# A change to a kernel

A Trainium2 kernel in Tile. Each change is traced through the code before it is run; then its result is given, and at the end why.

## The reference

~~~python
import numpy as np
def setup_inputs():
    m, k, n = 4096, 4096, 4096
    return {
        "a": np.random.randn(m, k).astype(np.float32),
        "b": np.random.randn(k, n).astype(np.float32),
        "bias": np.random.randn(n).astype(np.float32),
    }
def reference(a: np.ndarray, b: np.ndarray, bias: np.ndarray) -> np.ndarray:
    return np.tanh(np.matmul(a, b) + bias)
import numpy as _np_drawn
_drawn = setup_inputs
def setup_inputs():
    _np_drawn.random.seed(43460892)
    return _drawn()
~~~

## The kernel

This version passes the check below.

~~~python
from contextlib import ExitStack
import concourse.bass as bass
import concourse.tile as tile
from concourse import mybir
from concourse._compat import with_exitstack
from concourse.bass import ds
P = 128
QP = 32
NB = 512
NCW = 2 * NB
T = 16
TB = 4
TP = T // 2
fp32 = mybir.dt.float32
fp16 = mybir.dt.float16
ADD = mybir.AluOpType.add
SUB = mybir.AluOpType.subtract
MUL = mybir.AluOpType.mult
TANH = mybir.ActivationFunctionType.Tanh
COPY = mybir.ActivationFunctionType.Copy
PRODUCTS = {
    0: ("m2", "s2", "b11"),
    2: ("m5", "s5", "b22"),
    4: ("m3", "a11", "d3"),
    5: ("m1", "s1", "d1"),
    6: ("m4", "a22", "d4"),
    8: ("m6", "s6", "e6"),
    10: ("m7", "s7", "e7"),
}
SLOTS = 7
QUADS = ("a11", "a12", "a21", "a22")
@with_exitstack
def kernel_body(
    ctx: ExitStack,
    tc: tile.TileContext,
    a: bass.AP,
    b: bass.AP,
    bias: bass.AP,
    out: bass.AP,
):
    nc = tc.nc
    M, K = a.shape
    K2, N = b.shape
    assert (M, K, K2, N) == (4096, 4096, 4096, 4096)
    NC = N // NCW
    NP = M // (2 * P)
    KQ = K // 4
    singles = ctx.enter_context(tc.tile_pool(name="singles", bufs=1))
    bops = ctx.enter_context(tc.tile_pool(name="bops", bufs=1))
    quads = ctx.enter_context(tc.tile_pool(name="quads", bufs=2))
    sums = ctx.enter_context(tc.tile_pool(name="sums", bufs=3))
    wide = ctx.enter_context(tc.tile_pool(name="wide", bufs=8))
    temps = ctx.enter_context(tc.tile_pool(name="temps", bufs=2))
    outs = ctx.enter_context(tc.tile_pool(name="outs", bufs=3))
    psum = ctx.enter_context(tc.tile_pool(name="psum", bufs=1, space=bass.MemoryType.PSUM))
    dram = ctx.enter_context(tc.tile_pool(name="dram", bufs=1, space=bass.MemoryType.DRAM))
    ctx.enter_context(tc.manual_schedule())
    def tt(out_, in0, in1, op):
        nc.vector.tensor_tensor(out=out_, in0=in0, in1=in1, op=op)
    zeros = singles.tile([P, NB], fp16, name="zeros")
    bias_bc = singles.tile([P, NCW], fp32, name="bias_bc")
    scratch = [dram.tile([P, 4, T, P], fp16, name=f"scratch_{i}") for i in range(NP)]
    nc.vector.memset(zeros, 0.0)
    banks = [psum.tile([P, NB], fp32, name=f"ps_{i}", tag=f"ps_{i}") for i in range(8)]
    for ps in banks:
        nc.tensor.matmul(ps, zeros[:, :P], zeros, start=True, stop=True)
    def bank(n, s, what):
        two = items[n][2] is not None
        if what == "z":
            return banks[4 + 2 * (n % 2) + (s if two else 0)]
        return banks[(0 if what == "d" else 2) + (s if two else n % 2)]
    items = []
    for c in range(NC):
        order = list(range(NP)) if c % 2 == 0 else list(range(NP - 1, -1, -1))
        duo = tuple(order[:2])
        items += [(c, duo, 0, c > 0), (c, duo, 1, c > 0)]
        items += [(c, (i,), None, False) for i in order[2:-2]]
        duo = tuple(reversed(order[-2:]))
        if c < NC - 1:
            items += [(c, duo, 0, False), (c, duo, 1, False)]
        else:
            items += [(c, (i,), None, False) for i in order[-2:]]
    per = len(items) // NC
    early = {0, 1, *range(3, NP - 2, 2), NP - 2, NP - 1}
    def again(n):
        return items[n][3]
    def stays(n):
        return n + 2 < len(items) and items[n + 2][3]
    def natural(n):
        c, pairs, part, _ = items[n]
        return not again(n) and (c == 0 or (c == 1 and pairs[0] not in early))
    def kept(n):
        c, pairs, part, _ = items[n]
        return natural(n) and (c == 1 or pairs[0] in early)
    nat, aset = {}, {}
    def load_nat(n, r):
        c, pairs, part, _ = items[n]
        for u in range(2):
            if part is None:
                tl = wide.tile([P, 2, KQ], fp16, name="nat", tag="wide")
                for q in (0, 2, 1, 3):
                    src = a[ds((2 * pairs[0] + r) * P + u * 2 * QP, 2 * QP), ds(q * KQ, KQ)]
                    nc.gpsimd.dma_start(
                        out=tl[ds(q * QP, QP), :, :],
                        in_=src.rearrange("(mb p) k -> p mb k", p=QP),
                    )
            else:
                tl = wide.tile([P, 4, 2, TP * QP], fp16, name="nat", tag="wide")
                for q in (0, 2, 1, 3):
                    for h in range(2):
                        k0 = q * KQ + h * T * QP + part * TP * QP
                        src = a[ds((2 * pairs[u] + r) * P, P), ds(k0, TP * QP)]
                        nc.gpsimd.dma_start(
                            out=tl[ds(q * QP, QP), :, h, :],
                            in_=src.rearrange("(mb p) k -> p mb k", p=QP),
                        )
            nat[n, r, u] = tl
    def quad(n, name):
        if name not in aset[n]:
            aset[n][name] = quads.tile([P, T, P], fp16, name=name, tag=name)
        return aset[n][name]
    def turn(n, name, u):
        c, pairs, part, _ = items[n]
        r, h = int(name[1]) - 1, int(name[2]) - 1
        if part is None:
            src = nat[n, r, u][:, :, ds(h * T * QP, T * QP)]
            dst = quad(n, name)[:, :, ds(u * 2 * QP, 2 * QP)]
        else:
            src = nat[n, r, u][:, :, h, :]
            dst = quad(n, name)[:, ds(u * TP, TP), :]
        nc.vector.transpose(
            dst.rearrange("P t (mb p) -> P mb t p", p=QP),
            src.rearrange("P mb (t x) -> P mb t x", x=QP),
        )
    def stored(n, name):
        c, pairs, part, _ = items[n]
        i = QUADS.index(name)
        if part is None:
            return [(quad(n, name), scratch[pairs[0]][:, i, :, :])]
        return [
            (quad(n, name)[:, ds(s * TP, TP), :], scratch[p][:, i, ds(part * TP, TP), :])
            for s, p in enumerate(pairs)
        ]
    def keep(n, name):
        if kept(n):
            for here, there in stored(n, name):
                nc.sync.dma_start(out=there, in_=here)
    def fetch(n, name):
        for here, there in stored(n, name):
            nc.sync.dma_start(out=here, in_=there)
    def asum(n, name):
        s = aset[n]
        x, y = {
            "s2": ("a21", "a22"), "s5": ("a12", "a11"), "s1": ("a22", "a11"),
            "s6": ("a21", "a11"), "s7": ("a22", "a12"),
        }[name]
        over = {"s6": "a21", "s7": "a12"}.get(name)
        if over is None or stays(n):
            s[name] = sums.tile([P, T, P], fp16, name=name, tag="sum")
        else:
            s[name] = s[over]
        tt(s[name], s[x], s[y], SUB)
    bop, raw = {}, {}
    def new_bop(name, blk):
        bop[name, blk] = bops.tile([P, TB, NB], fp16, name=f"{name}_{blk}", tag=f"{name}_{blk}")
        return bop[name, blk]
    def load_b(dst, c, blk, h, j):
        for q in (0, 2, 1, 3):
            k0 = q * KQ + h * T * QP + blk * TB * QP
            src = b[ds(k0, TB * QP), ds(c * NCW + j * NB, NB)]
            nc.gpsimd.dma_start(
                out=dst[ds(q * QP, QP)], in_=src.rearrange("(t x) n -> x t n", x=QP)
            )
    def load_raw(name, c, blk):
        raw[name, blk] = wide.tile([P, TB, NB], fp16, name=name, tag="wide")
        load_b(raw[name, blk], c, blk, *((0, 1) if name == "b12" else (1, 0)))
    def load_op(name, c, blk):
        load_b(new_bop(name, blk), c, blk, *((0, 0) if name == "b11" else (1, 1)))
    def bsum(name, blk):
        x, y, op = {
            "d3": ("b12", "b22", ADD), "d1": ("b11", "b22", SUB), "d4": ("b11", "b21", ADD),
            "e6": ("b11", "b12", ADD), "e7": ("b21", "b22", ADD),
        }[name]
        x, y = (bop[i, blk] if (i, blk) in bop else raw[i, blk] for i in (x, y))
        tt(new_bop(name, blk), x, y, op)
    def load_bias(c):
        src = bias[ds(c * NCW, NCW)]
        nc.sync.dma_start(
            out=bias_bc, in_=bass.AP(tensor=src.tensor, offset=src.offset, ap=[[0, P], *src.ap])
        )
    state, asides = {}, {}
    def product(n, what, left, right):
        c, pairs, part, _ = items[n]
        for s, pair in enumerate(pairs):
            st = state.setdefault((n, s), {})
            where = {"m2": "z", "m5": "z", "m1": "z", "m7": "z", "m3": "c", "m4": "d", "m6": "v"}[what]
            st[where] = bank(n, s, where)
            ts_ = range(T) if part is None else range(TP)
            for i, t in enumerate(ts_):
                at = aset[n][left][:, t + s * TP, :]
                tb = t if part is None else part * TP + t
                bt = bop[right, tb // TB][:, tb % TB, :]
                nc.tensor.matmul(
                    st[where], at, bt,
                    start=what == "m2" and i == 0, stop=i == len(ts_) - 1,
                    skip_group_check=True,
                )
            after(n, s, what, st)
    def store(o, pair, r, c, j):
        nc.sync.dma_start(
            out=out[ds((2 * pair + r) * P, P), ds(c * NCW + j * NB, NB)], in_=o
        )
    def new_out():
        return outs.tile([P, NB], fp32, name="o", tag="o")
    def result(src, *where):
        o = new_out()
        nc.scalar.activation(o, src, TANH)
        store(o, *where)
    def after(n, s, what, st):
        c, pairs, part, _ = items[n]
        pair = pairs[s]
        first, last = part in (None, 0), part in (None, 1)
        if what == "m2":
            add21 = bias_bc[:, :NB] if first else asides[pair][0]
            add12 = bias_bc[:, NB:] if first else asides[pair][1]
            st["d"] = bank(n, s, "d")
            tt(st["d"], st["z"], add21, ADD)
            st["s"] = temps.tile([P, NB], fp32, name="s", tag="sc")
            tt(st["s"], st["z"], add12, SUB)
        elif what == "m5":
            st["c"] = bank(n, s, "c")
            tt(st["c"], st["z"], st["s"], SUB)
        elif what == "m3":
            if last:
                st["cs"] = temps.tile([P, NB], fp32, name="cs", tag="sc")
                nc.scalar.copy(st["cs"], st["c"])
                if not first:
                    tt(st["cs"], st["cs"], asides[pair][2], ADD)
                result(st["c"], pair, 0, c, 1)
            else:
                asides[pair] = [
                    tl[:, i]
                    for tl in (wide.tile([P, 2, NB], fp32, name="aside", tag="wide") for _ in range(2))
                    for i in range(2)
                ]
                nc.scalar.copy(asides[pair][1], st["c"])
        elif what == "m1":
            if last:
                st["v"] = bank(n, s, "v")
                tt(st["v"], st["cs"], st["z"], SUB)
            else:
                st["v"] = bank(n, s, "v")
                nc.scalar.activation(st["v"], st["z"], COPY, scale=-1.0)
        elif what == "m4":
            if last:
                st["ds"] = temps.tile([P, NB], fp32, name="ds", tag="ds")
                nc.scalar.copy(st["ds"], st["d"])
                if not first:
                    tt(st["ds"], st["ds"], asides[pair][3], ADD)
                result(st["d"], pair, 1, c, 0)
            else:
                nc.scalar.copy(asides[pair][0], st["d"])
        elif what == "m6":
            if last:
                result(st["v"], pair, 1, c, 1)
            else:
                nc.scalar.copy(asides[pair][2], st["v"])
        else:
            if last:
                o = new_out()
                tt(o, st["ds"], st["z"], SUB)
                nc.scalar.activation(o, o, TANH)
                store(o, pair, 0, c, 0)
            else:
                nc.scalar.activation(asides[pair][3], st["z"], COPY, scale=-1.0)
    work = {}
    def at_slot(slot, f, *args):
        work.setdefault(slot, []).append((f, args))
    def prepare(n):
        s0 = SLOTS * (n - 1)
        if again(n):
            at_slot(s0, lambda: aset[n].update((i, aset[n - 2][i]) for i in QUADS))
        elif natural(n):
            at_slot(s0 - 7, load_nat, n, 1)
            at_slot(s0 - 4, load_nat, n, 0)
            for name, at in (("a22", (0, 0)), ("a21", (2, 2)), ("a11", (3, 4)), ("a12", (5, 5))):
                for u in range(2):
                    at_slot(s0 + at[u], turn, n, name, u)
                at_slot(s0 + at[1], keep, n, name)
        else:
            for name, at in (("a22", 0), ("a21", 1), ("a11", 2), ("a12", 4)):
                at_slot(s0 + at, fetch, n, name)
        late = stays(n)
        at_slot(s0 + 4, asum, n, "s2")
        at_slot(s0 + 6, asum, n, "s5")
        at_slot(s0 + 9, asum, n, "s1")
        at_slot(s0 + (12 if late else 8), asum, n, "s6")
        at_slot(s0 + (15 if late else 13), asum, n, "s7")
    def change(c, part, n):
        s0 = SLOTS * n
        blks = (2 * part, 2 * part + 1)
        for i, blk in enumerate(blks):
            at_slot(s0 + 1, load_op, "b11", c, blk)
            at_slot(s0 + 3, load_op, "b22", c, blk)
            at_slot(s0 + (4 if part else -3), load_raw, "b12", c, blk)
            at_slot(s0 + (8 if part else -2), load_raw, "b21", c, blk)
            at_slot(s0 + 8 + i, bsum, "d3", blk)
            at_slot(s0 + 9 + i, bsum, "e6", blk)
            at_slot(s0 + 11 + i, bsum, "d1", blk)
            at_slot(s0 + 12 + i, bsum, "d4", blk)
            at_slot(s0 + 13 + i, bsum, "e7", blk)
    for n in range(len(items)):
        aset[n] = {}
        prepare(n)
    for c in range(NC):
        change(c, 0, per * c - 2)
        change(c, 1, per * c - 1)
        at_slot(SLOTS * (per * c - 1) + 3, load_bias, c)
    for slot in range(min(work), SLOTS * len(items) + 4):
        for f, args in work.get(slot, ()):
            f(*args)
        for pos, p in PRODUCTS.items():
            n, r = divmod(slot - pos, SLOTS)
            if r == 0 and 0 <= n < len(items):
                product(n, *p)
_INS = ['a', 'b', 'bias']
_OUTS = [((4096, 4096), 'float32')]
def kernel(**inputs):
    import numpy as _np
    import concourse.bacc as _bacc
    import concourse.tile as _tile
    from concourse import mybir as _mybir
    from concourse.bass_utils import run_bass_kernel_spmd as _run
    nc = _bacc.Bacc("TRN2", target_bir_lowering=False, num_devices=1)
    arrays, args = {}, []
    for name in _INS:
        a = _np.ascontiguousarray(inputs[name])
        if a.dtype.kind in "iu":
            a = a.astype(_np.int64)
        arrays[f"in_{name}_dram"] = a
        args.append(nc.dram_tensor(f"in_{name}_dram", a.shape, _mybir.dt.from_np(a.dtype), kind="ExternalInput").ap())
    for i, (shape, dtype) in enumerate(_OUTS):
        dt = _mybir.dt.from_np(_np.dtype(dtype))
        args.append(nc.dram_tensor(f"out_{i}_dram", shape, dt, kind="ExternalOutput").ap())
    with _tile.TileContext(nc) as tc:
        kernel_body(tc, *args)
    r = _run(nc, [arrays], core_ids=[0])
    got = tuple(r.results[0][f"out_{i}_dram"] for i in range(len(_OUTS)))
    return got[0]
~~~

## The check

Each version is built for the chip and then run in the instruction-level simulator with its race detector on. The run must end, and the outputs must be finite and agree with the reference within bounds. A version can fail by a data race, a semaphore race, a deadlock, NaN or inf, wrong values, a read of memory that it has not written, or a refusal by the build. The simulator fills memory that was never written with NaN and refuses most reads of bytes that still belong to an earlier tile. Tile gives a tile its slot at its first write; tiles of one tag take their slots in the order in which the code first writes them, while other ready work may be reordered; a deadlock over slots is found when the kernel is built.

## Change 1, to the kernel above

~~~diff
--- before.py
+++ after.py
@@ -11,8 +11,11 @@
 T = 16
 TB = 4
 TP = T // 2
+PLAIN = 3
+WARM = 8
 fp32 = mybir.dt.float32
 fp16 = mybir.dt.float16
+bf16 = mybir.dt.bfloat16
 ADD = mybir.AluOpType.add
 SUB = mybir.AluOpType.subtract
 MUL = mybir.AluOpType.mult
@@ -27,8 +30,12 @@
     8: ("m6", "s6", "e6"),
     10: ("m7", "s7", "e7"),
 }
+FIRST = {0: 0, 2: 6, 4: 2, 5: 4, 6: 5, 8: 8, 10: 10}
 SLOTS = 7
 QUADS = ("a11", "a12", "a21", "a22")
+ORDER = "ABCCBAABCCBAABCCBAABCCBA"
+ROWS = {"A": (0, 1), "B": (2, 3), "C": (4, 5)}
+CTILES = (("e7_2", "e6_2"), ("e7_3", "e6_3"))
 @with_exitstack
 def kernel_body(
     ctx: ExitStack,
@@ -58,12 +65,8 @@
     def tt(out_, in0, in1, op):
         nc.vector.tensor_tensor(out=out_, in0=in0, in1=in1, op=op)
     zeros = singles.tile([P, NB], fp16, name="zeros")
-    bias_bc = singles.tile([P, NCW], fp32, name="bias_bc")
+    ident = singles.tile([P, P], fp16, name="ident")
     scratch = [dram.tile([P, 4, T, P], fp16, name=f"scratch_{i}") for i in range(NP)]
-    nc.vector.memset(zeros, 0.0)
-    banks = [psum.tile([P, NB], fp32, name=f"ps_{i}", tag=f"ps_{i}") for i in range(8)]
-    for ps in banks:
-        nc.tensor.matmul(ps, zeros[:, :P], zeros, start=True, stop=True)
     def bank(n, s, what):
         two = items[n][2] is not None
         if what == "z":
@@ -73,15 +76,15 @@
     for c in range(NC):
         order = list(range(NP)) if c % 2 == 0 else list(range(NP - 1, -1, -1))
         duo = tuple(order[:2])
-        items += [(c, duo, 0, c > 0), (c, duo, 1, c > 0)]
-        items += [(c, (i,), None, False) for i in order[2:-2]]
+        if c > 0:
+            items += [(c, duo, 0, True), (c, duo, 1, True)]
+        items += [(c, (i,), None, False) for i in order[2 if c else PLAIN:-2]]
         duo = tuple(reversed(order[-2:]))
         if c < NC - 1:
             items += [(c, duo, 0, False), (c, duo, 1, False)]
         else:
             items += [(c, (i,), None, False) for i in order[-2:]]
-    per = len(items) // NC
-    early = {0, 1, *range(3, NP - 2, 2), NP - 2, NP - 1}
+    early = {*range(5, NP - 2, 2), NP - 2, NP - 1}
     def again(n):
         return items[n][3]
     def stays(n):
@@ -105,33 +108,40 @@
                         in_=src.rearrange("(mb p) k -> p mb k", p=QP),
                     )
             else:
-                tl = wide.tile([P, 4, 2, TP * QP], fp16, name="nat", tag="wide")
+                tl = wide.tile([P, 4, KQ // 2], fp16, name="nat", tag="wide")
                 for q in (0, 2, 1, 3):
-                    for h in range(2):
-                        k0 = q * KQ + h * T * QP + part * TP * QP
-                        src = a[ds((2 * pairs[u] + r) * P, P), ds(k0, TP * QP)]
-                        nc.gpsimd.dma_start(
-                            out=tl[ds(q * QP, QP), :, h, :],
-                            in_=src.rearrange("(mb p) k -> p mb k", p=QP),
-                        )
+                    src = a[ds((2 * pairs[u] + r) * P, P), ds(q * KQ + part * KQ // 2, KQ // 2)]
+                    nc.gpsimd.dma_start(
+                        out=tl[ds(q * QP, QP), :, :],
+                        in_=src.rearrange("(mb p) k -> p mb k", p=QP),
+                    )
             nat[n, r, u] = tl
     def quad(n, name):
         if name not in aset[n]:
             aset[n][name] = quads.tile([P, T, P], fp16, name=name, tag=name)
         return aset[n][name]
+    def transpose(dst, src, lowest):
+        nb = src.shape[2]
+        split = [(0, nb, "P mb b (t x) -> P mb b t x")]
+        if lowest:
+            split = [(0, 1, "P mb b (x t) -> P mb b t x"), (1, nb - 1, split[0][2])]
+        for b0, n, order in split:
+            if n:
+                nc.vector.transpose(
+                    dst[:, ds(b0 * TB, n * TB), :].rearrange(
+                        "P (b t) (mb p) -> P mb b t p", t=TB, p=QP
+                    ),
+                    src[:, :, ds(b0, n), :].rearrange(order, t=TB),
+                )
     def turn(n, name, u):
         c, pairs, part, _ = items[n]
         r, h = int(name[1]) - 1, int(name[2]) - 1
+        src = nat[n, r, u].rearrange("P mb (b h k) -> P mb b h k", h=2, k=TB * QP)[:, :, :, h, :]
         if part is None:
-            src = nat[n, r, u][:, :, ds(h * T * QP, T * QP)]
             dst = quad(n, name)[:, :, ds(u * 2 * QP, 2 * QP)]
         else:
-            src = nat[n, r, u][:, :, h, :]
             dst = quad(n, name)[:, ds(u * TP, TP), :]
-        nc.vector.transpose(
-            dst.rearrange("P t (mb p) -> P mb t p", p=QP),
-            src.rearrange("P mb (t x) -> P mb t x", x=QP),
-        )
+        transpose(dst, src, h == 0 and not part)
     def stored(n, name):
         c, pairs, part, _ = items[n]
         i = QUADS.index(name)
@@ -161,16 +171,21 @@
             s[name] = s[over]
         tt(s[name], s[x], s[y], SUB)
     bop, raw = {}, {}
+    side = bops.tile([P, TB, NCW], fp16, name="side", tag="side")
     def new_bop(name, blk):
-        bop[name, blk] = bops.tile([P, TB, NB], fp16, name=f"{name}_{blk}", tag=f"{name}_{blk}")
+        if blk == 0 and name in ("b11", "e6"):
+            bop[name, blk] = side[:, :, ds(0 if name == "b11" else NB, NB)]
+        else:
+            bop[name, blk] = bops.tile([P, TB, NB], fp16, name=f"{name}_{blk}", tag=f"{name}_{blk}")
         return bop[name, blk]
     def load_b(dst, c, blk, h, j):
+        off = b.offset + (2 * blk + h) * TB * QP * N + c * NCW + j * NB
+        dx, dt = (1, QP) if h or blk else (TB, 1)
         for q in (0, 2, 1, 3):
-            k0 = q * KQ + h * T * QP + blk * TB * QP
-            src = b[ds(k0, TB * QP), ds(c * NCW + j * NB, NB)]
-            nc.gpsimd.dma_start(
-                out=dst[ds(q * QP, QP)], in_=src.rearrange("(t x) n -> x t n", x=QP)
-            )
+            src = bass.AP(
+                tensor=b.tensor, offset=off + q * KQ * N, ap=[[dx * N, QP], [dt * N, TB], [1, NB]]
+            )
+            nc.gpsimd.dma_start(out=dst[ds(q * QP, QP)], in_=src)
     def load_raw(name, c, blk):
         raw[name, blk] = wide.tile([P, TB, NB], fp16, name=name, tag="wide")
         load_b(raw[name, blk], c, blk, *((0, 1) if name == "b12" else (1, 0)))
@@ -183,12 +198,60 @@
         }[name]
         x, y = (bop[i, blk] if (i, blk) in bop else raw[i, blk] for i in (x, y))
         tt(new_bop(name, blk), x, y, op)
+    bias_bc = singles.tile([P, NCW], fp32, name="bias_bc")
     def load_bias(c):
         src = bias[ds(c * NCW, NCW)]
         nc.sync.dma_start(
             out=bias_bc, in_=bass.AP(tensor=src.tensor, offset=src.offset, ap=[[0, P], *src.ap])
         )
+    def bias_parts():
+        x = bops.tile([2 * QP, 2, NB], fp32, name="x", tag="d1_1")
+        parts = bops.tile([2 * QP, 3, NB], bf16, name="parts", tag="d4_1")
+        pick = bops.tile([2 * QP, 2, P], bf16, name="pick", tag="e6_1")
+        nc.vector.memset(zeros, 0.0)
+        nc.vector.memset(ident, 1.0)
+        nc.vector.memset(x[:, 0], 0.0)
+        for j in range(2):
+            nc.scalar.dma_start(out=x[ds(j * QP, 1), 0], in_=bias[ds(j * NB, NB)].unsqueeze(0))
+        nc.vector.memset(pick, 0.0)
+        for j in range(2):
+            nc.vector.memset(pick[ds(j * QP, 1), j], 1.0)
+        return x, parts, pick
+    def split_bias(i, x, parts, pick):
+        if i == 0:
+            nc.vector.tensor_scalar(
+                out=parts[:, 0], in0=x[:, 0], scalar1=3e38, scalar2=-3e38,
+                op0=mybir.AluOpType.min, op1=mybir.AluOpType.max,
+            )
+            tt(x[:, 1], x[:, 0], parts[:, 0], SUB)
+        else:
+            nc.vector.tensor_copy(parts[:, 1], x[:, 1])
+            tt(parts[:, 2], x[:, 1], parts[:, 1], SUB)
+    def spread_bias(x, parts, pick):
+        for j in range(2):
+            ps = psum.tile([P, NB], fp32, name="spread", tag=f"ps_{1 + j}")
+            for i in range(3):
+                nc.tensor.matmul(ps, pick[:, j], parts[:, i], start=i == 0, stop=i == 2)
+            nc.scalar.copy(bias_bc[:, ds(j * NB, NB)], ps)
     state, asides = {}, {}
+    def last_product(n, left, right):
+        c, (pair,), part, _ = items[n]
+        st = state[n, 0]
+        halves = (
+            (st["v"], ds(0, NB // 2), nc.sync), (st["w"], ds(NB // 2, NB // 2), nc.scalar)
+        )
+        for to, half, queue in halves:
+            for t in range(T):
+                nc.tensor.matmul(
+                    to[:, half], aset[n][left][:, t, :], bop[right, t // TB][:, t % TB, half],
+                    start=False, stop=t == T - 1, skip_group_check=True,
+                )
+            o = new_out()
+            nc.scalar.activation(o[:, half], to[:, half], TANH)
+            queue.dma_start(
+                out=out[ds((2 * pair + 1) * P, P), ds(c * NCW + NB + half.start, NB // 2)],
+                in_=o[:, half],
+            )
     def product(n, what, left, right):
         c, pairs, part, _ = items[n]
         for s, pair in enumerate(pairs):
@@ -247,7 +310,12 @@
         elif what == "m1":
             if last:
                 st["v"] = bank(n, s, "v")
-                tt(st["v"], st["cs"], st["z"], SUB)
+                if n < len(items) - 1:
+                    tt(st["v"], st["cs"], st["z"], SUB)
+                else:
+                    st["w"] = bank(n - 1, s, "z")
+                    for to, half in ((st["v"], ds(0, NB // 2)), (st["w"], ds(NB // 2, NB // 2))):
+                        tt(to[:, half], st["cs"][:, half], st["z"][:, half], SUB)
             else:
                 st["v"] = bank(n, s, "v")
                 nc.scalar.activation(st["v"], st["z"], COPY, scale=-1.0)
@@ -281,21 +349,34 @@
         if again(n):
             at_slot(s0, lambda: aset[n].update((i, aset[n - 2][i]) for i in QUADS))
         elif natural(n):
-            at_slot(s0 - 7, load_nat, n, 1)
-            at_slot(s0 - 4, load_nat, n, 0)
-            for name, at in (("a22", (0, 0)), ("a21", (2, 2)), ("a11", (3, 4)), ("a12", (5, 5))):
+            loads = {0: (-5, -4), 1: (0, 4), 2: (5, 6)}.get(n, (s0 - 7, s0 - 4))
+            for r in range(2):
+                at_slot(loads[1 - r], load_nat, n, r)
+            turns = {
+                0: (("a22", (-2, -1)), ("a21", (-2, -1)), ("a11", (0, 1)), ("a12", (0, 1))),
+                1: (("a22", (3, 3)), ("a21", (4, 5)), ("a11", (7, 7)), ("a12", (8, 8))),
+            }.get(n, [(i, (s0 + x, s0 + y)) for i, (x, y) in {
+                "a22": (0, 0), "a21": (2, 2), "a11": (3, 4), "a12": (5, 5)
+            }.items()])
+            for name, at in turns:
                 for u in range(2):
-                    at_slot(s0 + at[u], turn, n, name, u)
-                at_slot(s0 + at[1], keep, n, name)
+                    at_slot(at[u], turn, n, name, u)
+                if n:
+                    at_slot(at[1], keep, n, name)
         else:
             for name, at in (("a22", 0), ("a21", 1), ("a11", 2), ("a12", 4)):
                 at_slot(s0 + at, fetch, n, name)
         late = stays(n)
-        at_slot(s0 + 4, asum, n, "s2")
-        at_slot(s0 + 6, asum, n, "s5")
-        at_slot(s0 + 9, asum, n, "s1")
-        at_slot(s0 + (12 if late else 8), asum, n, "s6")
-        at_slot(s0 + (15 if late else 13), asum, n, "s7")
+        end_ = n == len(items) - 1
+        sums_at = {"s2": 4, "s5": 6, "s1": 9}
+        sums_at["s6"] = 12 if late else 13 if end_ else 8
+        sums_at["s7"] = 15 if late else 12 if end_ else 13
+        if n == 0:
+            sums_at = {"s2": 6, "s5": 9, "s1": 12, "s6": 13, "s7": 16}
+        elif n == 1:
+            sums_at.update({"s2": 6, "s5": 8, "s6": 10})
+        for name, at in sums_at.items():
+            at_slot(s0 + at, asum, n, name)
     def change(c, part, n):
         s0 = SLOTS * n
         blks = (2 * part, 2 * part + 1)
@@ -304,25 +385,215 @@
             at_slot(s0 + 3, load_op, "b22", c, blk)
             at_slot(s0 + (4 if part else -3), load_raw, "b12", c, blk)
             at_slot(s0 + (8 if part else -2), load_raw, "b21", c, blk)
-            at_slot(s0 + 8 + i, bsum, "d3", blk)
-            at_slot(s0 + 9 + i, bsum, "e6", blk)
-            at_slot(s0 + 11 + i, bsum, "d1", blk)
-            at_slot(s0 + 12 + i, bsum, "d4", blk)
-            at_slot(s0 + 13 + i, bsum, "e7", blk)
+            s1 = s0 + 2 * part + i
+            at_slot(s1 + 8, bsum, "d3", blk)
+            at_slot(s1 + 9, bsum, "e6", blk)
+            at_slot(s1 + 11, bsum, "d1", blk)
+            at_slot(s1 + 12, bsum, "d4", blk)
+            at_slot(s1 + 13, bsum, "e7", blk)
+    mb = {}
+    def opening_b(i, *js):
+        for j in js or (0, 1):
+            name = f"b{i % 2 + 1}{j + 1}"
+            if i % 2 == j:
+                load_op(name, 0, i // 2)
+            else:
+                load_raw(name, 0, i // 2)
+    def right(kt, j):
+        i, t = divmod(kt, TB)
+        name = f"b{i % 2 + 1}{j + 1}"
+        return (bop if i % 2 == j else raw)[name, i // 2][:, t, :]
+    def down(m, j, k0, k1, fresh=False, stop=False):
+        for kt in range(k0, k1):
+            nc.tensor.matmul(
+                mb[m % 4, j], aq[m, kt // T][:, kt % T, :], right(kt, j),
+                start=fresh and kt == k0, stop=stop and kt == k1 - 1, skip_group_check=True,
+            )
+    aq = {}
+    for h in range(2):
+        for m in range(4):
+            aq[m, h] = quads.tile([P, T, P], fp16, name=f"o{QUADS[m]}", tag=QUADS[m])
+        for m in ROWS["C"]:
+            aq[m, h] = bops.tile([P, T, P], fp16, name="ao", tag=CTILES[h][m - 4])
+    rest = [(temps, "sc"), (temps, "ds"), (outs, "o"), (temps, "sc"), (temps, "ds"), (outs, "o"), (outs, "o")]
+    taken = [0]
+    def narrow(name):
+        pool, tag = rest[taken[0] % len(rest)]
+        taken[0] += 1
+        return pool.tile([P, NB], fp32, name=name, tag=tag)
+    spill = {}
+    def put_aside(m, j):
+        spill[m, j] = narrow("spill")
+        nc.scalar.copy(spill[m, j], mb[m % 4, j])
+    def bring_back(m, j):
+        nc.scalar.copy(mb[m % 4, j], spill.pop((m, j)))
+    def add_bias(m, aside):
+        for j in range(2):
+            to = spill[m, j] if aside else mb[m, j]
+            tt(to, to, bias_bc[:, ds(j * NB, NB)], ADD)
+    landed = {}
+    def land(key, m, k0, nk, nrow=2):
+        tl = sums.tile([P, 4 * nrow, nk * QP], fp16, name="land", tag="sum")
+        for q in (0, 2, 1, 3):
+            src = a[ds(m * P, nrow * P), ds(q * KQ + k0 * QP, nk * QP)]
+            nc.gpsimd.dma_start(
+                out=tl[ds(q * QP, QP)], in_=src.rearrange("(mb p) k -> p mb k", p=QP)
+            )
+        landed[key] = (tl, m, k0, nk)
+    def turn_in(key, rows, k0=None, nk=None):
+        tl, m0, l0, ln = landed[key]
+        k0, nk = (l0, ln) if k0 is None else (k0, nk)
+        for m in rows:
+            src = tl[:, ds(4 * (m - m0), 4), ds((k0 - l0) * QP, nk * QP)]
+            transpose(
+                aq[m, k0 // T][:, ds(k0 % T, nk), :],
+                src.rearrange("P mb (b k) -> P mb b k", k=TB * QP), k0 == 0,
+            )
+    bias_tiles = bias_parts()
+    def fill(n, w):
+        ps = psum.tile([P, NB], fp32, name="warm", tag="ps_0")
+        for i in range(n):
+            nc.tensor.matmul(
+                ps[:, ds(0, w)], zeros[:, :P], zeros[:, :w], start=i == 0, stop=i == n - 1
+            )
+    fill(WARM, NB)
+    first = sums.tile([P, 4, 4, TB * QP], fp16, name="first", tag="sum")
+    coarse = bops.tile([P, 4, TB * QP], fp32, name="coarse", tag="d3_1")
+    for m in range(4):
+        src = a[ds(m * P, P), :].rearrange("p (q k) -> p q k", q=4)[:, :, ds(0, TB * QP)]
+        if m == 0:
+            nc.sync.dma_start(out=coarse, in_=src)
+        else:
+            nc.gpsimd.dma_start(out=first[:, m], in_=src)
+        if m == 1:
+            nc.gpsimd.affine_select(
+                out=ident, in_=ident, compare_op=mybir.AluOpType.is_equal, fill=0.0,
+                base=0, pattern=[[-1, P]], channel_multiplier=1,
+            )
+    new_bop("b11", 0)
+    raw["b12", 0] = side[:, :, ds(NB, NB)]
+    for t in range(0, TB, 2):
+        for q in (0, 2, 1, 3):
+            src = bass.AP(
+                tensor=b.tensor, offset=b.offset + (q * KQ + t) * N,
+                ap=[[TB * N, QP], [N, 2], [1, NCW]],
+            )
+            nc.gpsimd.dma_start(out=side[ds(q * QP, QP), ds(t, 2), :], in_=src)
+    land("C0", 4, 0, TP)
+    opening_b(1)
+    land("B1", 2, TB, TP)
+    def turn_first(m, copy):
+        if m == 0:
+            copy(first[:, m], coarse)
+            split_bias(0, *bias_tiles)
+        tp = psum.tile([P, TB, P], fp16, name="tp", tag=f"ps_{4 + m}")
+        for t in range(TB):
+            nc.tensor.transpose(tp[:, t, :], first[:, m, :].rearrange("P q (x t) -> P t (q x)", t=TB)[:, t], ident)
+        for t in range(0, TB, 2):
+            copy(aq[m, 0][:, ds(t, 2), :], tp[:, ds(t, 2), :])
+    turn_first(0, nc.vector.tensor_copy)
+    fill(3, NB)
+    turn_first(1, nc.scalar.copy)
+    fill(3, NB)
+    split_bias(1, *bias_tiles)
+    turn_first(2, nc.vector.tensor_copy)
+    fill(2, NB)
+    turn_first(3, nc.scalar.copy)
+    fill(2, NB)
+    spread_bias(*bias_tiles)
+    fill(4, NB)
+    land("A1", 0, TB, TP)
+    opening_b(2)
+    for m in range(4):
+        for j in range(2):
+            mb[m, j] = psum.tile([P, NB], fp32, name=f"ps_{2 * m + j}", tag=f"ps_{2 * m + j}")
+    banks = [mb[i] for i in ((3, 0), (0, 0), (2, 1), (1, 0), (2, 0), (0, 1), (3, 1), (1, 1))]
+    def end(m, j):
+        o = narrow("o")
+        nc.scalar.activation(o, mb[m % 4, j], TANH)
+        store(o, m // 2, m % 2, 0, j)
+    def visit(v):
+        g = ORDER[v]
+        i = ORDER[:v].count(g)
+        rows = ROWS[g]
+        across = [(m, j) for j in range(2) for m in rows]
+        if v == 0:
+            for m in range(4):
+                for j in range(2):
+                    down(m, j, 0, 2, True)
+        if i == 0 and g in "AB":
+            for m, j in across:
+                down(m, j, 2, TB, stop=True)
+                if g == "A":
+                    put_aside(m, j)
+            return
+        leaves = g != "B" and g != ORDER[v + 1]
+        for m, j in across if v > 4 else [(m, j) for m in rows for j in range(2)]:
+            down(m, j, TB * i, TB * (i + 1), i == 0, leaves or i == 7)
+            if i == 7:
+                end(m, j)
+            elif leaves:
+                put_aside(m, j)
+            other = m + 4 if g == "A" else m - 4
+            if leaves and (other, j) in spill:
+                bring_back(other, j)
+    def last_visit(j):
+        for m in ROWS["A"]:
+            down(m, j, 7 * TB, 8 * TB, stop=True)
+            end(m, j)
+    for slot, f, *args in (
+        (-22, turn_in, "C0", (4, 5)),
+        (-21, add_bias, 2, False), (-21, add_bias, 3, False),
+        (-20, add_bias, 0, True), (-20, add_bias, 1, True),
+        (-20, land, "C2", 4, TP, TP), (-20, opening_b, 3),
+        (-19, turn_in, "B1", (2, 3), TB, TB), (-19, turn_in, "B1", (2, 3), TP, TB),
+        (-18, turn_in, "A1", (0, 1), TB, TB), (-18, turn_in, "A1", (0, 1), TP, TB),
+        (-17, land, "B3", 2, 3 * TB, TP), (-17, land, "A3", 0, 3 * TB, TP), (-17, opening_b, 4),
+        (-17, add_bias, 4, True), (-17, add_bias, 5, True), (-17, bsum, "d4", 0),
+        (-16, turn_in, "C2", (4, 5)),
+        (-15, land, "C4", 4, T, TP), (-15, opening_b, 5),
+        (-15, bsum, "d3", 0), (-15, bsum, "e6", 0), (-14, bsum, "d1", 0), (-14, bsum, "e7", 0),
+        (-13, turn_in, "B3", (2, 3), 3 * TB, TB), (-13, turn_in, "B3", (2, 3), T, TB),
+        (-13, turn_in, "A3", (0, 1), 3 * TB, TB), (-13, turn_in, "A3", (0, 1), T, TB),
+        (-12, land, "B5", 2, 5 * TB, TP), (-12, land, "A5", 0, 5 * TB, TP), (-12, opening_b, 6),
+        (-12, bsum, "d4", 1), (-12, bsum, "d3", 1), (-11, bsum, "e6", 1), (-11, bsum, "d1", 1),
+        (-10, turn_in, "C4", (4, 5)), (-10, bsum, "e7", 1),
+        (-9, land, "C6", 4, 6 * TB, TP), (-9, opening_b, 7),
+        (-9, bsum, "d4", 2), (-8, bsum, "d3", 2), (-8, bsum, "e6", 2),
+        (-7, turn_in, "B5", (2, 3)), (-7, turn_in, "A5", (0, 1)),
+        (-6, land, "AB7", 0, 7 * TB, TB, 4),
+        (-6, bsum, "d1", 2), (-6, bsum, "e7", 2),
+        (-4, turn_in, "C6", (4, 5)),
+        (-3, bsum, "d4", 3), (-2, turn_in, "AB7", (2, 3)), (0, turn_in, "AB7", (0, 1)),
+        (2, bsum, "d3", 3), (3, bsum, "d1", 3), (4, bsum, "e6", 3), (4, bsum, "e7", 3),
+    ):
+        at_slot(slot, f, *args)
     for n in range(len(items)):
         aset[n] = {}
         prepare(n)
-    for c in range(NC):
-        change(c, 0, per * c - 2)
-        change(c, 1, per * c - 1)
-        at_slot(SLOTS * (per * c - 1) + 3, load_bias, c)
-    for slot in range(min(work), SLOTS * len(items) + 4):
+    for c in range(1, NC):
+        n = next(n for n in range(len(items)) if items[n][0] == c)
+        change(c, 0, n - 2)
+        change(c, 1, n - 1)
+        at_slot(SLOTS * (n - 1) + 3, load_bias, c)
+    for slot in range(1 - len(ORDER), SLOTS * len(items) + 4):
         for f, args in work.get(slot, ()):
             f(*args)
+        if slot < 0:
+            visit(slot + len(ORDER) - 1)
+        elif slot in (1, 5):
+            last_visit(slot // 4)
+        if slot in FIRST:
+            product(0, *PRODUCTS[FIRST[slot]])
         for pos, p in PRODUCTS.items():
             n, r = divmod(slot - pos, SLOTS)
-            if r == 0 and 0 <= n < len(items):
-                product(n, *p)
+            if r == 0 and 0 < n < len(items):
+                if n < len(items) - 1 or p[0] not in ("m6", "m7"):
+                    product(n, *p)
+                elif p[0] == "m6":
+                    product(n, *PRODUCTS[10])
+                else:
+                    last_product(n, *PRODUCTS[8][1:])
 _INS = ['a', 'b', 'bias']
 _OUTS = [((4096, 4096), 'float32')]
 def kernel(**inputs):
~~~

### Trace

1. Hunks in order.
 - Constants: `PLAIN`, `WARM`, `FIRST`, `ORDER`, `ROWS`, `CTILES`.
 - Setup: `ident` is added, and the eight zeroing matmuls and `banks` move.
 - `items`: column group 0 drops pairs 0-2, and `early` changes.
 - `load_nat`, `transpose`, `turn`, `load_b`: a new K order, with K block 0 strided by `TB`.
 - `side` holds `b11_0` and `e6_0`.
 - Bias is split into bf16 parts in tags `d1_1`, `d4_1`, `e6_1`.
 - `last_product`, `m1` and the sums of the last item change.
 - `prepare` gets special slots for items 0, 1 and 2, and `change` moves part-1 sums by two slots.
 - The opening (`land`, `visit`, `narrow`) uses tags `sum`, `sc`, `ds`, `o`, `a11`..`a22`, `e6_2`..`e7_3`, `ps_0`..`ps_7`.

2. Items. Group 0 has 11 singles (pairs 3..13) plus 2 duo items, 13 in all. The others have 16, so the total is 61. Kept in group 0: 5, 7, 9, 11, 13, 14, 15. Group 1 is natural and kept for 12, 10, 8, 6, 4, 3, 2 and duo (0,1). Every pair fetched later has one earlier `keep`. Pairs 0-2 of group 0 are rows m = 0..5, which `end` stores through `m // 2, m % 2`. Output is covered.

3. Do A and B agree on K? `turn` views K as `(b h k)` with k = 128, and `load_b` starts at `(2 * blk + h) * TB * QP`. For blk 0, h 0, B takes row `x*TB + t` and `transpose` uses `(x t)` under `lowest`. Other blocks use `t*QP + x` on both sides. Part 1 gives `lowest` False, which is right because its blocks are 2 and 3. The transpose patterns have at most four free dims (mb, b, t, x), inside the four step/num pairs the Trainium skill (SBUF) describes. Partition groups q stay 32 wide. Agreement holds.

4. Opening block 0. `first[:, m]` is [128, 4, 128]; `(q x)` merges since 32*4 = 128. Four fp16 transposes fill 1 KiB of one bank, in even unit-step runs, as the PSUM page requires. Row 0 comes through `coarse` by an uncast sync DMA, then a vector cast; the others cast on gpsimd. `side` is filled for t 0,1 and 2,3 over all q. `ident` is memset to ones, then masked with p - j == 0.

5. Bias. `x[:, 0]` is zeroed, then rows 0 and 32 are loaded. `parts` 0, 1, 2 are all written on 64 partitions, and `pick` has ones at rows 0 and 32. The three matmuls reconstruct fp32 to about 24 bits, and `bias_bc` is copied before `add_bias`. Rows 2, 3 are added in PSUM at slot -21, rows 0, 1 in the spill at -20, rows 4, 5 at -17. Each is added once, and `spill[4, j]` exists since v3 (slot -20).

6. Visits by hand. v0: `down(m, j, 0, 2, True)` for m 0..3, then A takes kt 2, 3 and is put aside. v1: B kt 2, 3. v2: C kt 0..3 with start. v3: C kt 4..7, put aside, A brought back. Middle, v12: A kt 16..19, put aside, C back. v21: C ends, A back. v22: B ends. v23 becomes `last_visit` at slots 1 and 5 (`slot // 4` = 0, 1). Each group gets all 32 tiles.
 Are the copies into PSUM accumulated? The previous matmuls set bits on all 512 columns and 128 partitions, and later `down` uses start False, so they add.

7. A tiles before use: C0 at -22 for v2 (-21); B1 at -19 for v4 (-19); A1 at -18 for v5; C2 at -16 for v8 (-15); B3/A3 at -13 for v10; C4 at -10 for v14 (-9); B5/A5 at -7 for v16; C6 at -4 for v20 (-3); AB7 at -2 for v22 and 0 for slot 1. Work runs before the visit.
 `sum` has three slots: C2 replaces C0, B3/A3 replace B1/A1, AB7 replaces B5 (turned -7), s2 of item 0 replaces A5. Each earlier reader is already in the code.

8. Spill slots. The sequence sc, ds, o, sc, ds, o, o gives each slot back about seven takes later. A spill lives about four takes: index 3 frees after index 7 and is reused at 10; index 5 frees after index 10, before `o` is taken again at 12. No cycle.

9. Wide. Opening raws are tiles 1..7. Item 0 takes 8..11 at -5, -4; item 1 takes 12, 13 at slot 0 and 14, 15 at slot 4. `b12_3` is read by `e6` at slot 4; the table was appended before `prepare`, so the read comes before the load of tile 14. `b21_3` is read by `last_visit(0)` at 1 and `e7` at 4, also before the load of tile 15. `last_visit(1)` reads `b22_3`, a bop.
 At a group change with S = 7(n-2), `b21` of part 1 is last read at S+23 and the next nat load is at S+24.

10. B sums. `d3` blk 0 precedes `e6` blk 0 at -15, which overwrites `b12_0` in `side`; its last matmul was v2 (-21). `e7_3`/`e6_3` hold C rows until v21 (-2) and are taken at slot 4. In `change`, `d3` blk 3 lands at s0+11, while old `d3` is read at s0+4 and the new part-1 product comes a full item later.

11. Item 0. `FIRST` runs m2 0, m4 2, m5 4, m3 5, m1 6, m6 8, m7 10. With s0 = -7 the sums are s2 -1, s5 2, s1 5, s6 6, s7 9, each before use. `m4` touches only `d`, set in `m2`, so its move is harmless. Banks: z (2,0), d (3,0), c/v (2,1), all rows B, ended at v22. Item 1 from slot 7 takes (3,1), (0,0), (1,0); A ended at slots 1 and 5.

12. Quads with two slots. Item 1 a22 at 3 needs `aq[3,1]`, last read at -1; a11 at 7 needs `aq[0,1]`, last read at slot 5. Item 2 a22 is written at slot 7, yet `s7` of item 0 reads its a22 at slot 9. Is that a cycle? The turn must wait for the subtraction, which stands later in the code. The subtraction needs a22 and a12 of item 0, turned by slot 1, and the `s5` read of a12 at slot 2; nothing in it depends on item 2. By the check's rule other ready work may be reordered while the first write waits, so it goes ahead. Only strict code order would lock here. This remains the weakest place.

13. Last item, n = 60: z is banks[4], w is banks[6] of item 59, last read at its m7 (slot 423), written at 425. s7 is at 425 for m7 at 428; s6 is at 426 for `last_product` at 430, the last slot of the range. Halves go to different banks with set bits and both are stored.

14. Space: singles 5376, bops 114688, quads 32768, sums 12288, wide 32768, temps 8192, outs 6144, sum 212224 bytes. The Trainium skill (SBUF) leaves about 208 KiB. It fits by about 600.

15. Weighing. No wrong index, missing write or unordered bank was met. The riskiest access is item 2's a22 at slot 7 against `s7` of item 0 at slot 9, closed by `tt(s[name], s[x], s[y], SUB)` being ready independently. A build deadlock there is the main remaining chance. The forecast is a pass.

Verdict before the run: it passes the check (chance of passing: 73 in 100).

### Result

The version deadlocked.

~~~text
DeadlockException: Deadlock detected!
Tile a22_1127 (needed by I-1128, InstStreamTranspose from kernel.py::130) is waiting for a slot of tag 'a22' (without tag= or offset=, a tile's tag is its name) of pool 'quads' (bufs=2); all of that tag's slots are held by a22_1006, a22_856.
Tile nat_1214 (needed by I-1215, InstDMACopy from kernel.py::106) is waiting for a slot of tag 'wide' of pool 'wide' (bufs=8); all of that tag's slots are held by nat_1013, nat_1018, nat_1047, nat_1052, nat_1095, nat_1100, nat_1131, nat_1136.
If the tiles on a line above must be live at the same time, raise bufs= for their tag or give some of them another tag.
  line 616, in kernel: with _tile.TileContext(nc) as tc:
~~~

## Trying a fix

Step 12 found this: a22_1127 is item 2's `a22`, waiting for a22_856, item 0's, held for `s7` at slot 9. That subtraction is not issued past the blocked transpose. nat_1214 follows: item 1's `a12` turn, at slot 8, is stuck too. Only `"s7": 16` sets it off.

~~~diff
--- before.py
+++ after.py
@@ -373,5 +373,5 @@
         sums_at["s7"] = 15 if late else 12 if end_ else 13
         if n == 0:
-            sums_at = {"s2": 6, "s5": 9, "s1": 12, "s6": 13, "s7": 16}
+            sums_at = {"s2": 6, "s5": 9, "s1": 12, "s6": 13, "s7": 13}
         elif n == 1:
             sums_at.update({"s2": 6, "s5": 8, "s6": 10})
~~~

Item 0's `s7` moves to slot 6, before item 2's `a22` at 7. It overwrites `a12` only after `s5` at slot 2, and `m7` reads it at 10. Item 1's `a12` turn then precedes the `nat` load at 10. No tile or byte is added. The recounted `sum`, `wide` and spill slots free up in code order. A numerical or race fault hidden by the failed build is the remaining risk. Chance of passing: 83 in 100.

The patched version passed the check.

The run confirms that placing item 0's `s7` in slot 6 cures the deadlock; no second fault showed. It does not separate the reading of the `wide` line from the `a22` cure, and the patched version was not run on a chip. Given up is the change's later place for that one subtraction: it now stands before item 1's slot 7 and 8 turns. The printed sums table shows no other place to mend.

## Why change 1 failed

The deciding rule comes from the message and the code: under `ctx.enter_context(tc.manual_schedule())`, a first write without a slot holds back later work on its own engine, whether or not that work is ready. Before the change every item for which `stays(n)` is false had `s7` at `s0 + 13`, one slot before item n+2, if there is one, first writes its `a22` at `s0 + 14`.

On a chip. The build stops while the instructions are being ordered, so no program exists and nothing reaches a chip.

The trace in hindsight. Step 12 met the exact pair, slot 7 against slot 9, then dismissed it: "other ready work may be reordered while the first write waits, so it goes ahead". That permission was stretched to a later instruction of the same engine as the blocked transpose, without weighing `ctx.enter_context(tc.manual_schedule())`. Step 15 repeated it when it called the access closed.

The value 15 for `s7` is no precedent for 16: it is used only under `stays(n)`, where item n+2 reuses tiles and takes no slot. Item 0 with 16 was the only other case past 14.

Step 1 said that the eight zeroing matmuls move, but the diff deletes them; the opening's `start` matmuls set the bits instead, and this played no part in the deadlock. Step 11 checked only that `s7` comes before its matmul (9 before 10), not before the tag's next first write. Recounted, the item count of 61, the wide order and the 212224 bytes hold.

To carry over. When a change under `manual_schedule` moves a tile's last reader, compare its slot with the slot of the first write `bufs` tiles later in that tag. If both are on one engine whose order `manual_schedule` fixes and the tag's other slots are still held, the reader must come earlier in the code, even when its own operands are ready, unless `bufs=` is raised or another tag is given.
